# A change to a kernel

A Trainium2 kernel in Tile. Each change is traced through the code before it is run; then its result is given, and at the end why.

## The inputs

From the reference program:

~~~python
D_MODEL = 1024
BATCH = 1
SEQ = 2048
DEPTH = 1
EPS = 1e-6
N_HEADS_ATT = 8
N_KV_HEADS = 2
HEAD_DIM_ATT = 64
GROUP_SIZE = N_HEADS_ATT // N_KV_HEADS
WINDOW = 128
BLOCK = 128
N_HEADS_M = 4
HEAD_DIM_M = 128
CHUNK = 128
CONV_WIDTH = 3
ATT_Q = N_HEADS_ATT * HEAD_DIM_ATT
ATT_KV = N_KV_HEADS * HEAD_DIM_ATT
M_W = N_HEADS_M * HEAD_DIM_M
MIX_WIDTH = ATT_Q + M_W
N_GATES = 4 * N_HEADS_M
IN_SIZES = [ATT_Q, ATT_KV, ATT_KV, M_W, M_W, M_W, M_W, N_GATES]
IN_COLS = int(sum(IN_SIZES))
IN_SPLITS = [int(s) for s in np.cumsum(IN_SIZES)[:-1]]
D_FF = ((8 * D_MODEL // 3 + 255) // 256) * 256
N_MOD = 6
kernel_name = "hymba_style_attn_mlstm_encoder_layer"
_drawn_inputs = setup_inputs
def setup_inputs(seed: int = 0) -> dict:
    key = jax.random.key(seed)
    ks = jax.random.split(key, 20)
    nrm = lambda k, shape, scale: jax.random.normal(k, shape, jnp.float32) * scale
    gain = lambda k, shape: 1.0 + 0.02 * jax.random.normal(k, shape, jnp.float32)
    fb = jnp.linspace(3.0, 6.0, N_HEADS_M, dtype=jnp.float32)
    b_gates = jnp.concatenate([
        nrm(ks[8], (DEPTH, N_HEADS_M), 0.1),
        fb + nrm(ks[9], (DEPTH, N_HEADS_M), 0.1),
        nrm(ks[10], (DEPTH, N_HEADS_M), 0.1),
        fb + nrm(ks[11], (DEPTH, N_HEADS_M), 0.1),
    ], axis=-1)
    return {
        "x": nrm(ks[0], (BATCH, SEQ, D_MODEL), 1.0),
        "c": nrm(ks[1], (BATCH, D_MODEL), 1.0),
        "w_mod": nrm(ks[2], (DEPTH, D_MODEL, N_MOD * D_MODEL), D_MODEL ** -0.5),
        "b_mod": nrm(ks[3], (DEPTH, N_MOD * D_MODEL), 0.02),
        "g_norm1": gain(ks[4], (DEPTH, D_MODEL)),
        "w_in": nrm(ks[5], (DEPTH, D_MODEL, IN_COLS), D_MODEL ** -0.5),
        "conv_w": nrm(ks[6], (DEPTH, CONV_WIDTH, 2 * M_W), CONV_WIDTH ** -0.5),
        "conv_b": nrm(ks[7], (DEPTH, 2 * M_W), 0.02),
        "b_gates": b_gates,
        "sink": nrm(ks[12], (DEPTH, N_HEADS_ATT), 0.5),
        "g_attn_out": gain(ks[13], (DEPTH, ATT_Q)),
        "g_mlstm_out": gain(ks[14], (DEPTH, M_W)),
        "w_out": nrm(ks[15], (DEPTH, MIX_WIDTH, D_MODEL), MIX_WIDTH ** -0.5),
        "g_norm2": gain(ks[16], (DEPTH, D_MODEL)),
        "w_ffn_in": nrm(ks[17], (DEPTH, D_MODEL, 2 * D_FF), D_MODEL ** -0.5),
        "w_ffn_out": nrm(ks[18], (DEPTH, D_FF, D_MODEL), D_FF ** -0.5),
        "g_final": gain(ks[19], (D_MODEL,)),
    }
def setup_inputs(seed=0):
    import zlib
    import numpy as np
    out = dict(_drawn_inputs(seed))
    spreads = {}
    factors = {'g_norm1': 6.535,
     'conv_b': 200.0,
     'sink': 8.0,
     'g_attn_out': 63.798,
     'g_mlstm_out': 100.645,
     'g_norm2': 13.715,
     'g_final': 22.283}
    for name, (base, spread) in spreads.items():
        noise = np.random.default_rng([zlib.crc32(name.encode()), seed]).standard_normal(out[name].shape)
        drawn = base * np.exp(spread * noise) if base else spread * noise
        out[name] = __import__('jax').numpy.asarray(drawn.astype(out[name].dtype))
    for name, factor in factors.items():
        out[name] = (out[name] * factor).astype(out[name].dtype)
    return out
~~~

## The kernel

This version passes the check below. Parts that the changes do not touch are left out, as marked.

~~~python
import math
from collections import deque
from contextlib import ExitStack
from itertools import chain, islice
import concourse.bass as bass
import concourse.tile as tile
from concourse import mybir
from concourse.masks import make_identity
from concourse._compat import with_exitstack
F32 = mybir.dt.float32
F32R = mybir.dt.float32r
BF16 = mybir.dt.bfloat16
# ... lines 13 to 15 left out
MUL, ADD, SUB, MAX, MIN = ALU.mult, ALU.add, ALU.subtract, ALU.max, ALU.min
PSUM = bass.MemoryType.PSUM
DRAM = bass.MemoryType.DRAM
P = 128
T = 2048
D = 1024
KT = D // P
NT = T // P
NB = T // 512
DFF = 2816
HA, KV, HD = 8, 2, 64
HM = 4
# ... lines 28 to 31 left out
def hybrid_layer_kernel(
    ctx: ExitStack, tc: tile.TileContext,
    x, c, w_mod, b_mod, g_norm1, w_in, conv_w, conv_b, b_gates, sink,
    g_attn_out, g_mlstm_out, w_out, g_norm2, w_ffn_in, w_ffn_out, g_final, out,
):
    nc = tc.nc
    pe, dve, act, pool, sp = nc.tensor, nc.vector, nc.scalar, nc.gpsimd, nc.sync
# ... lines 39 to 41 left out
    cp = ctx.enter_context(tc.tile_pool(name="const", bufs=1))
    dp = ctx.enter_context(tc.tile_pool(name="dram", bufs=1, space=DRAM))
    pp = ctx.enter_context(tc.tile_pool(name="psum", bufs=2, space=PSUM))
    def bank(tag, name):
        return pp.tile([P, 512], F32, tag=tag, name=name, bufs={"g": 2, "a": 2, "b": 1, "c": 2, "d": 1}[tag])
    def mm3(o, lh, ll, rh, rl, first, last, skip=False):
        pe.matmul(o, lh, rh, start=first, stop=False, skip_group_check=skip)
        pe.matmul(o, lh, rl, start=False, stop=False, skip_group_check=skip)
        pe.matmul(o, ll, rh, start=False, stop=last, skip_group_check=skip)
    vst_d = dp.tile([T, KV, 2, HD], F32, name="vst_d")
    vaug_d = dp.tile([T, HM, 129], F32, name="vaug_d")
    qk_d = dp.tile([2, HM, NB, P, 512], F32, name="qk_d")
    qst_d = dp.tile([HA, P, T], F32, name="qst_d")
    kst_d = dp.tile([KV, 2, P, T], F32, name="kst_d")
# ... lines 56 to 63 left out
    ident = cp.tile([P, P], F32, name="ident")
    make_identity(nc, ident)
    ones_r = cp.tile([P, P], F32R, name="ones_r")
    dve.memset(ones_r.bitcast(F32), 1.0)
    ones = ones_r.bitcast(F32)
    cols = cp.tile([P, 112], F32, name="cols")
    sc_col = cp.tile([P, KT], F32, name="sc_col")
    mod = cp.tile([P, 6, KT], F32, name="mod")
    gs1 = cp.tile([P, KT], F32, name="gs1")
    gs2 = cp.tile([P, KT], F32, name="gs2")
    cvw = cp.tile([P, 3, KT], F32, name="cvw")
    cvb = cp.tile([P, KT], F32, name="cvb")
    gml = cp.tile([P, HM], F32, name="gml")
    O_G1, O_BM, O_G2, O_CB, O_CW, O_GA, O_GM, N_A, N_B = 0, 8, 56, 64, 72, 96, 100, 56, 48
    def rsqrt(pl, v, n, d, tag, bufs=2):
        vv, hh, yi, a = (pl.tile([P, n], dt, tag=tag + i, name=tag + i, bufs=bufs)
# ... lines 80 to 87 left out
        for _ in range(3):
# ... lines 89 to 94 left out
    def put_soon(k, f, *args):
        soon.append([k, f, args])
    def beat(k=1):
# ... lines 98 to 101 left out
        for _, f, args in sorted(due, key=lambda e: e[0]):
            f(*args)
    def pull(n=1):
        while n > 0:
# ... lines 106 to 108 left out
            elif next(fill[0], None) is None:
# ... lines 110 to 114 left out
        while any(f is g for f in fill):
            pull()
    def split(src, hi, lo):
        act.activation(hi, src, AF.Copy)
        dve.tensor_tensor(lo, src, hi.bitcast(F32), SUB)
    xs, s2s = ExitStack(), ExitStack()
    hp = ctx.enter_context(tc.tile_pool(name="big", bufs=1, side="left"))
    def big(i, name, shape=(P, 2, 512), dt=F32R):
        return hp.tile(list(shape), dt, tag=f"big{i}", name=name)
    class Kt:
        def __init__(self, n, name):
            self.t = [[big(8 * n + 4 * z + i, name) for i in range(4)] for z in range(2)]
# ... lines 127 to 129 left out
    def squares(pl, xt):
        ssq = pl.tile([P, 4], F32, tag="ssq", name="ssq")
        for i in range(4):
            square(pl, xt, i, ssq)
        return ssq
    def square(pl, xt, i, ssq):
        jk = pl.tile([P, D], BF16, tag="junk", name="junk", bufs=1)
        act.activation(jk, xt[i], AF.Square, accum_out=ssq[:, i:i + 1])
    def scaled(xt, r, on_act=False):
        for i in range(4):
            if on_act:
                act.activation(xt[i], xt[i], AF.Copy, scale=r[:, i:i + 1])
            else:
                dve.tensor_scalar(xt[i], xt[i], r[:, i:i + 1], None, MUL)
    def turned(t, xt, k, tag, gs, shift):
        ps = bank(tag, "trn")
        for i in range(4):
            pe.transpose(ps[:, i * P:(i + 1) * P], xt[i][:, k * P:(k + 1) * P], ident)
        act.activation(t, ps, AF.Identity, bias=shift[:, k:k + 1], scale=gs[:, k:k + 1])
    def turned_split(pl, xt, k, gs, shift, dst):
        t = pl.tile([P, 512], F32, tag="ntmp", name="ntmp", bufs=2)
        turned(t, xt, k, "bd"[k % 2], gs, shift)
        dve.tensor_copy(dst(0, k), t)
        dve.tensor_tensor(dst(1, k), t, dst(0, k).bitcast(F32), SUB)
    wm_slots = deque(range(8, 16))
    def load_mod(m, z):
        r = []
        for k in range(0, KT, 2):
            w = big(wm_slots[0], "wmod", (P, 2, 512), F32)
            wm_slots.rotate(-1)
            sp.dma_start(w, w_mod[k * P:(k + 2) * P, m * D + z * 512:m * D + (z + 1) * 512]
# ... lines 161 to 195 stand in the diff
        wslots.rotate(-1)
        r = pl.tile([P, D], F32, tag="wraw", name="wraw", bufs=1)
        v = lambda t: t.rearrange("p (a b) -> p a b", a=KT)
        sp.dma_start(v(r), w_in[:, c0:c0 + P].rearrange("(k p) c -> p k c", p=P))
        yield None
        hi = pl.tile([P, D], F32R, tag=f"w{i}h", name="whi", bufs=1)
        lo = pl.tile([P, D], F32R, tag=f"w{i}l", name="wlo", bufs=1)
        act.activation(hi, r, AF.Copy)
        for u in range(4):
            q = slice(u * 256, (u + 1) * 256)
            pool.tensor_tensor(lo[:, q], r[:, q], hi[:, q].bitcast(F32), SUB)
            yield v(hi), v(lo)
    def proj_cols(c0):
        *_, w = cols_steps(c0)
        return w
    ready, coming = deque(), deque()
    def next_cols():
        w = ready.popleft()
        if coming and not ready:
            g = cols_steps(coming.popleft())
            put_soon(6, next, g)
            for u in range(3):
                put_soon(40 + 5 * u, next, g)
            put_soon(55, lambda: ready.append(next(g)))
        return w
    maskb = cp.tile([P, 2, P], F32, name="maskb")
    s1 = xs.enter_context(tc.tile_pool(name="sx", bufs=2, side="left", reuse_waits="tile"))
    with tc.tile_pool(name="sw", bufs=2, side="right", reuse_waits="tile") as sw:
        hand, pre = ExitStack(), ExitStack()
        others = {getattr(mybir.EngineType, e) for e in ("DVE", "Activation", "Pool", "SP")}
        hand.enter_context(tc.manual_schedule(engines={mybir.EngineType.PE}))
# ... lines 227 to 233 stand in the diff
            r = []
            for i in range(4):
                t = (big(20 + 4 * n + i, "xt", (P, D), F32) if n in (1, 2) else
                     s1.tile([P, D], F32, tag="x4", name="xt", bufs=4))
                sp.dma_start(t, x[(4 * n + i) * P:(4 * n + i + 1) * P, :])
                r.append(t)
            return r
        xts = [load_x(0)]
        wm = {(m, 0): load_mod(m, 0) for m in (1, 0)}
        ps = bank("a", "colps")
        pe.transpose(ps[:, :KT], c8, ident[:KT, :KT])
        cc8 = s1.tile([P, KT], F32, name="cc8", bufs=1)
        th = s1.tile([P, KT], F32, name="th", bufs=1)
        dve.tensor_copy(cc8, ps[:, :KT])
# ... lines 248 to 253 stand in the diff
            dve.tensor_copy(cols[:, o:o + n], ps[:, :n])
        columns_of(0, 0, N_A)
        dve.memset(maskb, 0.0)
        pool.affine_select(maskb[:, 0, :], maskb[:, 0, :], pattern=[[1, P]], compare_op=ALU.is_ge,
                           fill=NEG, base=0, channel_multiplier=-1)
# ... lines 259 to 265 stand in the diff
        BD = (slice(0, 4), slice(4, 8))
        def scales(z):
            dve.scalar_tensor_tensor(gs1[:, BD[z]], mod[:, 1, BD[z]], 1.0, cols[:, O_G1 + 4 * z:O_G1 + 4 * z + 4], ADD, MUL)
        def load_nat(z):
            w4 = w_in[z * 512:(z + 1) * 512].rearrange("(k p) c -> p k c", p=P)
            r = [big(16 + 4 * z, "wnr", (P, 4, 144), F32)] + [big(17 + 4 * z + i, "wnr", (P, 2, 512), F32) for i in range(2)]
            sp.dma_start(r[0][:, :, 0:128], w4[:, :, C_VA:C_VA + 128])
            sp.dma_start(r[0][:, :, 128:144], w4[:, :, C_G:C_G + 16])
            for i in range(2):
                sp.dma_start(r[1 + i], w4[:, 2 * i:2 * i + 2, C_VM:C_VM + 512])
            return r
# ... lines 277 to 286 stand in the diff
        def nat_lo(k):
            dve.tensor_tensor(wl[:, k, 144:], nat_part(k), wh[:, k, 144:].bitcast(F32), SUB)
        def norm1(n, xt):
            hT.append(Kt(n, f"hT{n}"))
            if n > 1:
                scaled(xt, rsqrt(s1, ssq2 if n == 2 else squares(s1, xt), 4, D, "rs"))
            yield True
            for k in range(KT):
                turned_split(s1, xt, k, gs1, mod[:, 0, :], hT[n])
                yield True
        wrow = deque(["big24", "big25", "big26", "big27"])
        def mod_row(m):
            for z in range(2):
                acc = sw.tile([P, 512], F32, tag="macc", name="macc", bufs=1)
                if m == 2:
                    br = s1.tile([1, 512], F32, tag="mrow", name="brow", bufs=1)
                    sp.dma_start(br, b_mod[:, m * D + z * 512:m * D + (z + 1) * 512])
                for k in range(0, KT, 2):
                    w = (hp if "b" in wrow[0] else sw if "m" in wrow[0] else wp).tile([P, 2, 512], F32, tag=wrow[0], name="wmod", bufs=1)
# ... lines 306 to 308 left out
                    for i in range(2):
                        if k + i == 0:
                            dve.tensor_scalar(acc, w[:, 0, :], sc_col[:, 0:1], None, MUL)
                        else:
                            dve.scalar_tensor_tensor(acc, w[:, i, :], sc_col[:, k + i:k + i + 1], acc, MUL, ADD)
                hi = sw.tile([P, 512], F32R, tag="macch", name="macch", bufs=1)
                lo = sw.tile([P, 512], F32R, tag="maccl", name="maccl", bufs=1)
                split(acc, hi, lo)
                yield True
                ps = bank("c", "modrow")
# ... lines 319 to 321 left out
                    dve.tensor_tensor(br, ps[:1, :], br, ADD)
                    sp.dma_start(gate_d[0:1, z * 512:(z + 1) * 512], br)
                    continue
                row = sw.tile([P, 512], F32, tag="macch", name="mrow", bufs=1)
                act.activation(row, ps, AF.Copy)
                for k in range(4):
                    rk = row[:, k * P:(k + 1) * P]
                    dve.tensor_tensor_reduce(out=rk, in0=rk, in1=ident, op0=MUL, op1=ADD, scale=1.0, scalar=0.0,
                                             accum_out=mod[:, m, 4 * z + k:4 * z + k + 1])
            if m != 2:
                o = O_BM + m * KT
                dve.tensor_tensor(mod[:, m, :], mod[:, m, :], cols[:, o:o + KT], ADD)
        def nat_mm(n, i, pa, pv, ks):
            for o, cs in ((pa[:, :NA], slice(0, NA)), (pv[:, :NV], slice(NA, NA + NV))):
                for k in ks:
                    lh, ll = (hT[n](s, k, slice(i * P, (i + 1) * P)) for s in (0, 1))
                    mm3(o, lh, ll, wh[:, k, cs], wl[:, k, cs], k == 0, k == KT - 1)
# ... lines 339 to 351 stand in the diff
            tps[k] = ps = bank("bd"[k % 2], "trn")
            for i in range(4):
                pe.transpose(ps[:, i * P:(i + 1) * P], x0[i][:, k * P:(k + 1) * P], ident)
        def turn(k):
            t = s1.tile([P, 512], F32, tag="ntmp", name="ntmp", bufs=2)
            act.activation(t, tps.pop(k), AF.Identity, bias=mod[:, 0, k:k + 1], scale=gs1[:, k:k + 1])
            act.activation(h0(0, k), t, AF.Copy)
            tps[k] = t
        def low(k):
            dve.tensor_tensor(h0(1, k), tps.pop(k), h0(0, k).bitcast(F32), SUB)
# ... lines 362 to 466 stand in the diff
                w_first = proj_cols(C_KM)
            for i in range(4):
                tt = 4 * n + i
                if tt < 3:
                    pa, pv = ops[i]
                else:
                    pa, pv = bank("g", "pa"), bank("a", "pv")
                ev = EVERY[n][i]
                if tt == 7:
                    columns_of(1, N_A, N_B)
# ... lines 477 to 483 stand in the diff
                    deque(nrm, 0)
                    wrow = deque(["w1h", "w1l", "wm0", "wm1"])
                    xs.close()
# ... lines 487 to 493 stand in the diff
                dve.tensor_tensor(vs[:, :, 1, :], pav, vs[:, :, 0, :].bitcast(F32), SUB)
                dve.tensor_tensor(gn[:, :, :, :, tt], pa[:, 128:144].rearrange("p (d y h) -> p y d h", d=2, y=2), bgv, ADD)
# ... lines 496 to 505 stand in the diff
    rT, wT, eT, dec = (s2.tile([P, P], F32, name=n, bufs=1) for n in ("rT", "wT", "eT", "dec"))
    def proj_mm(ps, w, n):
        for k in range(KT):
            for i in range(3):
                pe.matmul(ps, w[i == 2][:, k, :], hT[n](i == 1, k), start=(k == 0 and i == 0),
                          stop=(k == KT - 1 and i == 2))
                yield True
    def conv_tile(j, h):
        w = next_cols()
        kk = j * HM + h
        w0, w1, w2 = (cvw[:, i, kk:kk + 1] for i in range(3))
        edge = s2.tile([P, 2 * NB], F32, tag="edge", name="edge")
        prev = None
        def sides(a, ps):
            dve.scalar_tensor_tensor(a[:, 1:], ps[:, :511], w0, a[:, 1:], MUL, ADD)
            dve.scalar_tensor_tensor(a[:, :511], ps[:, 1:], w2, a[:, :511], MUL, ADD)
# ... lines 522 to 526 left out
        for n in range(NB):
            ps = bank("g", "gps")
# ... lines 529 to 531 left out
            act.activation(edge[:, 2 * n:2 * n + 2], ps[:, 0:512:511], AF.Copy)
# ... lines 533 to 540 left out
    def qk_att(pl, tags, j):
        w = next_cols()
        for n in range(NB):
            ps = bank("g", "gps")
            yield from proj_mm(ps, w, n)
            ts = slice(n * 512, (n + 1) * 512)
            if tags is None:
                t = pl.tile([P, 2, 512], F32R, tag="mamm"[n % 2 * 2:][:2], name="qhl")
                hi, lo = t[:, 0], t[:, 1]
            else:
                hi = pl.tile([P, 512], F32R, tag=tags[0][0], name="qhi", bufs=tags[0][1])
                lo = pl.tile([P, 512], F32R, tag=tags[1][0], name="qlo", bufs=tags[1][1])
            s = 0.125 if j < 4 else 1.0
            act.activation(hi, ps, AF.Copy, scale=s)
            put_soon(6, dve.scalar_tensor_tensor, lo, ps, s, hi.bitcast(F32), MUL, SUB)
            at = 8
            for i in range(2):
                rs = slice(i * 64, (i + 1) * 64)
                for y, t in enumerate((hi, lo)):
# ... lines 560 to 564 left out
    def o_tiles(heads, blocks, ws_):
        if not ws_:
            ws_.extend(proj_cols(C_OM + h * P) for h in heads)
        for n in blocks:
            for h, w in zip(heads, ws_):
                ps = bank("g", "gps")
                yield from proj_mm(ps, w, n)
                pl, tag = oslots[0]
                oslots.rotate(-1)
                t = pl.tile([P, 512] if tag == "oth" else [P, 2, 512], F32, tag=tag, name="oth", bufs=1)
# ... lines 575 to 583 left out
    def load_v(h, n):
        va = s2.tile([P, 4, 129], F32, tag="mv", name="mv", bufs=2)
        sp.dma_start(va, vaug_d[n * 512:(n + 1) * 512, h, :].rearrange("(c p) d -> p c d", p=P))
        return va
# ... lines 588 to 593 left out
    def mlstm(h, nb, nf, last):
        DS = float(128 ** -0.5)
        row = lambda d, cc: d * 64 + h * NT + cc
        cb = s2.tile([P, NT, 129], F32, tag="cb", name="cb", bufs=1)
        eTv = eT.rearrange("p (d r) -> p d r", d=2)
        def load_bc(cc):
            bc = s2.tile([P, 4, P], F32, tag="bc", name="bc", bufs=3)
            sp.dma_start(bc.rearrange("p j t -> p (j t)"), bc_d[h, cc].rearrange("j t -> (j t)").partition_broadcast(P))
            return bc
        kns = {}
        def k_chunk(k_c, va_c, d, cc):
            kn = kns.get(cc)
            if kn is None:
                tp = bank("a", "ktp")
                pe.transpose(tp[:, :P], k_c, ident)
                kn = kns[cc] = s2.tile([P, P], F32, tag=f"kn{cc}", name="kn", bufs=1)
                act.activation(kn, tp[:, :P], AF.Copy)
            vw = s2.tile([P, 129], F32, tag="vw", name="vw", bufs=4)
            rr = row(d, cc)
            act.activation(vw, va_c, AF.Copy, scale=wT[:, rr:rr + 1])
            return kn, vw
        def kv_mm(kn, vw, tag="a"):
            kvp = bank(tag, "kvp")
# ... lines 617 to 622 left out
        def decays(cc):
            for d in range(2):
                rr = row(d, cc)
# ... lines 626 to 628 left out
        blk.update(last)
        for cc in list(range(NT - 1, 0, -1)) + [0, 0, 0]:
# ... lines 631 to 640 left out
            if cc:
                todo.append((cc, *k_chunk(blk[n][0][:, i * P:(i + 1) * P], blk[n][1][:, i, :], 1, cc)))
                pull(nb - nb // 2)
            if len(todo) > 2 or (todo and not cc):
# ... lines 645 to 648 left out
                else:
                    rr = row(1, c_)
# ... lines 651 to 657 left out
        def scores(cc):
# ... lines 659 to 661 left out
            qt, kt, va = blk[n]
            q_c, k_c, va_c = qt[:, i * P:(i + 1) * P], kt[:, i * P:(i + 1) * P], va[:, i, :]
            s = bank("bd"[cc % 2], "sps")
            pe.matmul(s[:, :P], k_c, q_c, start=True, stop=True)
            sc = s2.tile([P, 2, P], F32, tag="sc", name="sc")
            dve.scalar_tensor_tensor(sc, s[:, :P].unsqueeze(1).to_broadcast([P, 2, P]), DS, ngs.pop(cc), MUL, MUL)
            kv = k_chunk(k_c, va_c, 0, cc) if cc < NT - 1 else None
            qs = s2.tile([P, 2, P], F32, tag="qs", name="qs")
            pool.tensor_tensor(qs, q_c.unsqueeze(1).to_broadcast([P, 2, P]), bcs.pop(cc)[:, 2:4, :], MUL)
# ... lines 671 to 677 left out
        def state(cc, kv):
# ... lines 679 to 683 left out
            else:
                rr = row(0, cc)
                dve.scalar_tensor_tensor(cn, cf, dec[:, rr:rr + 1], kvp[:, :129], MUL, ADD)
        def products(cc, sc, qs, va_c):
            n, i = divmod(cc, 4)
            num = bank("c", "num").rearrange("p (d w) -> p d w", d=2)
# ... lines 690 to 697 left out
            hst, ssq = out_[n]
# ... lines 699 to 705 left out
            put_soon(4, lambda: act.activation(jk, hst[:, i, :], AF.Square, accum_out=ssq[:, i:i + 1]))
            if i == 3:
                put_soon(8, scaled_rows, hst, ssq)
                later.append([10 if n == NB - 1 and h + 1 < HM else 5, lambda: store(n, hst)])
        def scaled_rows(hst, ssq):
            r = rsqrt(s2, ssq, 4, P, "mr")
            pool.tensor_tensor(hst, hst, r.unsqueeze(2).to_broadcast([P, 4, P]), MUL)
        def store(n, hst):
            tp = bank("a", "htp")
            for i in range(4):
                pe.transpose(tp[:, i * P:(i + 1) * P], hst[:, i, :], ident)
            og = s2.tile([P, 512], F32, tag="og", name="og", bufs=1)
            act.activation(og, tp, AF.Copy, scale=gml[:, h:h + 1])
            put_soon(4, sp.dma_start, mxm_d[n, :, :, h], og.rearrange("p (c t) -> p c t", c=4))
        for cc in range(NT + 1):
            tick()
            if cc == NT - 3 and h + 1 < HM:
                last = load_last(h + 1)
# ... lines 724 to 733 left out
        return last
    def att_loads(bi, kv):
        k0, k1 = max(0, bi - 1), min(NT - 1, bi + 1)
        nk = k1 - k0 + 1
        ks = slice(k0 * P, (k1 + 1) * P)
# ... lines 739 to 741 left out
        sp.dma_start(kk[:, :, :nk * P].bitcast(F32), kst_d[kv, :, :, ks].rearrange("z p t -> p z t"))
        v = s3.tile([P, 3, P], F32R, tag="av", name="av", bufs=4)
        sp.dma_start(v[:, :nk, :].bitcast(F32), vst_d[ks, kv].rearrange("(n p) z d -> p n (z d)", p=P))
        return bi, kv, nk, (k0 - bi + 1) * P, q, kk, v
    class Unit:
# ... lines 747 to 752 left out
        def score(self, g):
            h, NK = self.kv * 4 + g, self.NK
            s = bank("abaa"[g], "as")
# ... lines 756 to 762 left out
            self.p.append(p)
        def normalize(self, alone):
# ... lines 765 to 769 left out
            for g in range(4):
                p = self.p[g][:, :self.NK]
                if alone and g % 2:
                    act.activation(p, p, AF.Copy, scale=dn[:, g:g + 1])
                else:
                    pool.tensor_scalar(p, p, dn[:, g:g + 1], 0.0, MUL, ADD)
        def transpose(self, i):
            if i >= self.nk:
                return
            tp = bank("bcc"[i], "atp")
            for g in range(4):
                pe.transpose(tp[:, g * P:(g + 1) * P], self.p[g][:, i * P:(i + 1) * P], ident)
# ... lines 782 to 784 left out
            self.pt.append((hi, lo))
        def values(self, i):
            if i >= self.nk:
                return
            if i == 0:
                self.o = bank("d", "ao")
# ... lines 791 to 793 left out
            if i == self.nk - 1:
                t = s3.tile([64, 512], F32, tag="at", name="at")
                act.activation(t, self.o[64:128, :], AF.Copy)
# ... lines 797 to 801 left out
    def gt(name, w=1):
        t = gbig[:, next(free), :P]
        return t if w == 1 else t[:, :w]
    def gates():
        ps = bank("c", "gps")
        gnf = gn.rearrange("p y d h c -> p y (d h c)")
        for y in range(2):
            pe.transpose(ps[:, y * P:(y + 1) * P], gnf[:, y, :], ident)
# ... lines 810 to 815 left out
        act.activation(fg, ps[:, P:2 * P], AF.Copy)
        act.activation(ig, ps[:, :P], AF.Copy)
# ... lines 818 to 835 left out
        dve.tensor_tensor_scan(b[lo_], ones[lo_], l[lo_], 0.0, MUL, ADD)
        dve.tensor_tensor_scan(b[hi_, ::-1], ones[hi_, ::-1], l[hi_, ::-1], 0.0, MUL, ADD)
        yield 36
        dve.tensor_reduce(out=pick, in_=ident.rearrange("p (q c) -> p q c", c=NT), axis=mybir.AxisListType.X, op=ADD)
        for sl, o in ((lo_, spot[lo_]), (hi_, spot[hi_, ::-1])):
            dve.tensor_reduce(out=o, in_=ident[sl].rearrange("p (q c) -> p c q", c=NT), axis=mybir.AxisListType.X, op=ADD)
        dve.tensor_copy(rowm, ident[:8, :8].unsqueeze(2).to_broadcast([8, 8, NT]))
# ... lines 843 to 851 left out
        ps = bank("c", "rps")
# ... lines 853 to 864 left out
        dve.tensor_tensor(rx, rowm, rw[:, 2].unsqueeze(1).to_broadcast([8, 8, NT]), MUL)
        yield 102
        ps = bank("c", "cps")
        pe.matmul(ps[:, :2 * NT], rowm.rearrange("q r c -> q (r c)"), rw[:, :2].rearrange("q j c -> q (j c)"), start=True, stop=True)
        pe.matmul(ps[:, P:2 * P], ones[:8, :], rx.rearrange("q r c -> q (r c)"), start=True, stop=True)
# ... lines 870 to 874 left out
        act.activation(dec[:, :64], ps[:, P:P + 64], AF.Copy)
        act.activation(q4(dec[:, 64:])[:, :, ::-1], q4(ps[:, P + 64:2 * P]), AF.Copy)
# ... lines 877 to 890 left out
        ps = bank("c", "gps2")
        for j, s in enumerate((r, wr, em)):
            pe.transpose(ps[:, j * P:(j + 1) * P], s, ident)
        for j, o in enumerate((rT, wT, eT)):
# ... lines 895 to 901 left out
    def w_out_gate(c_):
        gb = (wp.tile([P, 2, 256], F32, tag="oth", name="gb", bufs=1) if c_ else
              s2.tile([P, 2, 256], F32, tag="og", name="gb", bufs=1))
        for m in range(2):
            sp.dma_start(gb[:, m, :], gate_d[0, m * 512 + c_ * 256:m * 512 + (c_ + 1) * 256].partition_broadcast(P))
        return gb
    def w_out_ops():
        at_ = [(c_, k) for c_ in range(2) for k in range(4)]
        ready, gb = deque([w_out_load(*at_[0])]), [w_out_gate(0)]
        ready.append(w_out_load(*at_[1]))
        gb.append(w_out_gate(1))
        out_ = ()
        for n, (c_, k) in enumerate(at_):
# ... lines 915 to 925 left out
            if 0 < n < len(at_) - 1:
                ready.append(w_out_load(*at_[n + 1]))
# ... lines 928 to 943 left out
    due = [0, next(steps[1])]
# ... lines 945 to 952 left out
    for i in range(2 * 96 + 60):
        for j, g in enumerate(steps):
            while due[j] <= i:
                due[j] = next(g)
        if i == 150:
            t = s2.tile([P, 512], F32, tag="og", name="mqk", bufs=1)
            sp.dma_start(t, qk_d[1, 0, NB - 1])
            last = {NB - 1: (t, load_v(0, NB - 1))}
        if i == 222:
            last[NB - 2] = load_qk(0, 1, NB - 2), load_v(0, NB - 2)
# ... lines 963 to 965 left out
    first = [qk_att(s2, tags2, j) for j in (4, 0, 1, 2)]
    fill.extend(first)
    def o_first():
        yield from o_tiles((0,), range(NB), [next_cols()])
    fill.append(o_first())
    oslots.append((wp, "oth"))
    for h in range(HM):
# ... lines 973 to 975 left out
        last = mlstm(h, 3, 11, last)
    for _ in range(6):
        tick()
        pull(5)
    for g in first:
        finish_fill(g)
    win.close()
    assert len(fill) == 1 and not later
    s2s.close()
# ... lines 985 to 990 left out
    sp.dma_start(skb, sink[0].partition_broadcast(P))
# ... lines 992 to 1003 left out
    TO = [4 * n + i for n in BO for i in range(4)]
# ... lines 1005 to 1008 left out
    def start_wo(u):
        hl = [[big(4 * u + 2 * z + i, "wo") for i in range(2)] for z in range(2)]
        wo.append(hl)
        for i in range(2):
            sp.dma_start(hl[1][i].bitcast(F32), wo_d[u, 2 * i:2 * i + 2].rearrange("k p t -> p k t"))
    def finish_wo(u):
        for hi, lo in zip(*wo[u]):
            act.activation(hi, lo.bitcast(F32), AF.Copy)
            dve.tensor_tensor(lo, lo.bitcast(F32), hi.bitcast(F32), SUB)
    class Pair:
        def __init__(self, p):
            self.tt = TO[2 * p]
            self.pl = m1 if p % 2 else mx if p else w0
            self.ops, self.order = {}, deque((0, 1, 4, 3, 2, 5, 6) if p else range(7))
        def load_a(self):
            self.a = self.pl.tile([P, 2, 4, P], F32, tag="ma", name="ma", bufs=1)
            sp.dma_start(self.a.rearrange("p i k t -> p (i k) t"),
                         mxa_d.rearrange("n (k p) t -> (n k) p t", p=P)[4 * self.tt:4 * self.tt + 8].rearrange("a p t -> p a t"))
        def load_m(self):
            self.m = self.pl.tile([P, 2, 4, P], F32, tag="mm", name="mm", bufs=1)
            sp.dma_start(self.m, mxm_d[self.tt // 4, :, self.tt % 4:self.tt % 4 + 2])
        def load_gate(self):
            self.og = wp.tile([P, 2, 4, P], F32, tag="wraw", name="og", bufs=1)
            sp.dma_start(self.og, og_d[self.tt // 4, :, self.tt % 4:self.tt % 4 + 2])
        def square(self, i, sq):
            act.activation(sq, self.a[:, i], AF.Square)
            pool.tensor_tensor(sq[:, 0:2], sq[:, 0:2], sq[:, 2:4], ADD)
            pool.tensor_tensor(sq[:, 0], sq[:, 0], sq[:, 1], ADD)
        def diagonal(self, r, dg):
            self.dg = dg
            for i in range(2):
                dve.tensor_scalar(dg[:, i], ident, r[:, i:i + 1], None, MUL)
        def scale(self):
            rb = bank("c", "arb")[:, :256].rearrange("p (i t) -> p i t", i=2)
            for i in range(2):
                pe.matmul(rb[:, i], ones, self.dg[:, i], start=True, stop=True)
            self.a11, self.a21, self.a12, self.a22 = (t[:, i].rearrange("p k t -> p (k t)") for t in (self.a, self.m) for i in range(2))
            self.s2, self.t1, self.t4 = None, self.a11, self.a12
            for k in range(4):
                dve.scalar_tensor_tensor(self.a[:, :, k], self.a[:, :, k], cols[:, O_GA + k:O_GA + k + 1], rb, MUL, MUL)
# ... lines 1049 to 1054 left out
        def s1(self):
# ... lines 1056 to 1058 left out
        def hi(self):
# ... lines 1060 to 1062 left out
            act.activation(self.ops[u][:, 0, :], self.f, AF.Copy)
# ... lines 1064 to 1069 left out
    def columns(ps, i, sq):
        pe.matmul(ps[:, i:i + 1], sq[:, 0], ones[:, 0:1], start=True, stop=True)
# ... lines 1072 to 1097 left out
    order = [(bi, kv) for kv in range(KV) for bi in range(NT)]
# ... lines 1099 to 1101 left out
    for s_ in range(len(order) + 2):
# ... lines 1103 to 1115 left out
        if s_ + 2 < len(order):
            ahead.append(att_loads(*order[s_ + 2]))
# ... lines 1118 to 1125 left out
        if s_ > 20:
            next(chain0, None)
# ... lines 1128 to 1130 left out
    assert next(chain0, None) is None and len(wo) == 2
    finish_wo(0)
    finish_wo(1)
    s3s.close()
    mx = mxs.enter_context(tc.tile_pool(name="mx", bufs=2, side="right", reuse_waits="tile"))
    mring = deque([(mx, "m0"), (mx, "m1")] + [(wp, f"w{i}{z}") for i in (1, 0) for z in "hl"]
                  + [(hp, f"big{i}") for i in range(28, 32)])
    oslots.append((mx, "mm"))
    def mring_tile(name):
        pl, tag = mring[0]
        mring.rotate(-1)
        return pl.tile([P, 2, 512], F32R, tag=tag, name=name, bufs=1)
    def load_xr(tt):
        xr = mx.tile([P, D], F32, tag="xr", name="xr", bufs=5)
        sp.dma_start(xr, x[tt * P:(tt + 1) * P, :])
# ... lines 1146 to 1150 left out
    def out_proj(pr, xr, after):
        M0, M1 = slice(0, 512), slice(512, 1024)
        b1, b2, b5 = bank("g", "ops"), bank("c", "ops"), bank("a", "ops")
        for u, (ps, first, i, m) in enumerate(((b1, True, 0, M0), (b2, True, 0, M0), (b1, False, 0, M1), (b5, True, 1, M1),
                                               (b1, False, 1, M1), (b5, False, 0, M1), (b1, False, 1, M0))):
            w, (hi, lo) = pr.ops[u], wo[u]
            for k in range(4):
                ks = slice(k * P, (k + 1) * P)
                mm3(ps, w[:, 0, ks], w[:, 1, ks], hi[k // 2][:, k % 2, :], lo[k // 2][:, k % 2, :],
                    first and k == 0, k == 3, True)
                if k == 3:
                    dve.tensor_tensor(xr[i][:, m], xr[i][:, m], ps, ADD)
                    if u > 4:
                        i = u - 5
                        sp.dma_start(x1_d[(pr.tt + i) * P:(pr.tt + i + 1) * P, :], xr[i])
# ... lines 1166 to 1171 left out
    xr = [load_xr(nxt.tt)]
    sq = w1.tile([P, 2, 4, P], F32, tag="msq", name="msq", bufs=1)
    for i in range(2):
        nx2.square(i, sq[:, i])
    pull(8)
    ps = bank("a", "aps")
    for i in range(2):
        pe.matmul(ps[:, i:i + 1], nxt.t[:, 2 + i], ones[:, 0:1], start=True, stop=True)
# ... lines 1180 to 1192 left out
    nxt.s1()
# ... lines 1194 to 1202 left out
    xr.append(load_xr(nxt.tt + 1))
# ... lines 1204 to 1207 left out
    nx2.s1()
# ... lines 1209 to 1211 left out
    for _ in range(2):
        nxt.both()
    for hi, lo in zip(*wo[4]):
        act.activation(hi, lo.bitcast(F32), AF.Copy)
# ... lines 1216 to 1219 left out
    class Rows:
        def __init__(self, p, xr):
            self.xr, self.z, self.cs = xr, p // 2, slice(p % 2 * 256, p % 2 * 256 + 256)
            self.ssq = xd.tile([P, 2], F32, tag="ssq", name="ssq")
            self.t, self.n = [], 0
        def square(self, i):
            jk = xd.tile([P, D], BF16, tag="junk", name="junk", bufs=1)
            act.activation(jk, self.xr[i], AF.Square, accum_out=self.ssq[:, i:i + 1])
# ... lines 1228 to 1236 left out
        def turn(self, k):
            t = self.new()
            ps = bank("bd"[self.n % 2], "trn")
            self.n += 1
            for j in range(4):
                pe.transpose(ps[:, j * P:(j + 1) * P], self.xr[j % 2][:, (k + j // 2) * P:(k + j // 2 + 1) * P], ident)
            for j in range(2):
                act.activation(t[:, j * 256:j * 256 + 256], ps[:, j * 256:j * 256 + 256], AF.Identity,
                               bias=mod[:, 3, k + j:k + j + 1], scale=gs2[:, k + j:k + j + 1])
            return t
# ... lines 1247 to 1283 left out
    def norm2(hh, z, tags, lead):
# ... lines 1285 to 1290 left out
        for _ in range(lead):
            yield True
        ssq = xp.tile([P, 4], F32, tag="ssq", name="ssq")
# ... lines 1294 to 1341 left out
    def ring_tile(name, shape=(P, 2, 512)):
        pl, tag = ring[0]
        ring.rotate(-1)
        return pools[pl].tile(list(shape), F32R, tag=tag, name=name, bufs=1)
# ... lines 1346 to 1359 left out
    def weights(raw, early=False, add=pool):
        g, a21, a22 = raw
        a11, a12 = g[:, :512], g[:, 512:]
        ws_ = {}
        def part(n, f):
            t = ws_[n] = ring_tile(n)
            act.activation(t[:, 0, :], f, AF.Copy)
            dve.tensor_tensor(t[:, 1, :], f, t[:, 0, :].bitcast(F32), SUB)
# ... lines 1368 to 1386 left out
        yield [ws_[n] for n in ("A11", "A12", "S2", "S1", "S3", "S4", "A22")]
# ... lines 1388 to 1392 left out
    for p in range(NPR):
        cur, nxt, nx2, xr0 = nxt, nx2, nx3, xr
        prev, rows, at = rows, None, 8 + int(bool(put_off)) if p else 20
        after = lambda u: None
# ... lines 1397 to 1406 left out
        for i in range(28):
# ... lines 1408 to 1422 left out
            if p == 0:
# ... lines 1424 to 1431 left out
                if i == 22:
                    w0s.close()
                    xd = xds.enter_context(tc.tile_pool(name="xd", bufs=2, side="left", reuse_waits="tile"))
# ... lines 1435 to 1481 left out
    xp = ctx.enter_context(tc.tile_pool(name="xp", bufs=2, side="left", reuse_waits="tile"))
    with tc.tile_pool(name="ff", bufs=1, side="right", reuse_waits="tile") as ff:
        NJ = DFF // P
        def ot(name, shape=(P, 512), dt=F32):
# ... lines 1486 to 1493 left out
        def pair(hh, j, ws_, hop, after=lambda u: None, then=lambda u: None, turn=False):
            add = dve if turn else pool
            def prod(u, ps, first=False):
                w, (hi, lo) = ws_[u], hop[u]
                for k in range(4):
                    ks = slice(k * P, (k + 1) * P)
# ... lines 1500 to 1562 left out
        def gate2():
            row = lambda n, dt=F32: ff.tile([P, D], dt, tag="xt", name=n, bufs=4)
            wr, acc, br = [row("wmod") for _ in range(2)], row("macc"), row("brow")
# ... lines 1566 to 1594 left out
        for n, (hh, j) in enumerate(units[:-1]):
            ws_, turn = nxt_w, n == NJ - 1
# ... lines 1597 to 1628 left out
        def from_ring(rg, name, shape):
            pl, tag = rg[0]
            rg.rotate(-1)
            return pools[pl].tile(list(shape), F32R, tag=tag, name=name, bufs=4 if tag == "xt" else 1)
# ... lines 1633 to 1669 left out
        def op_w(u, k):
            x0, x1_, y = (W2[b].get(k) for b in range(3))
# ... lines 1672 to 1717 left out
        def load_gfb():
            for m in range(2):
                gfb.append(ff.tile([P, 512], F32, tag="sf", name="gfb", bufs=2))
# ... lines 1721 to 1738 left out
        def square(z, m, o):
            jk = xp.tile([P, D], BF16, tag="junk", name="junk", bufs=1)
            act.activation(jk[:, M[m]], z[:, M[m]], AF.Square, accum_out=o)
        def row1(i):
            tt = TO[8 * (i // 4) + 4 + i % 4]
# ... lines 1744 to 1746 left out
            ssq = xp.tile([P, 2], F32, tag="fssq", name="fssq")
# ... lines 1748 to 1761 left out
        def evac(u, i, ps):
            if u == "A11":
                ra.append(big(16 + i, "ra", (P, D), F32))
            if u == "S3":
                rb.append(big(24 + i, "rb", (P, D), F32) if i < 4 else ff.tile([P, D], F32, tag="xt", name="rb", bufs=4))
# ... lines 1767 to 1776 left out
            else:
                row0_half(i, 0, ps)
                tt = TO[8 * (i // 4) + i % 4]
# ... lines 1780 to 1827 left out
def kernel(**inputs):
# ... lines 1829 to 1835 left out
    for name in _INS:
        a = _np.ascontiguousarray(inputs[name])
        arrays[f"in_{name}_dram"] = a
        args.append(nc.dram_tensor(f"in_{name}_dram", a.shape, _mybir.dt.from_np(a.dtype), kind="ExternalInput").ap())
    for i, (shape, dtype) in enumerate(_OUTS):
        dt = _mybir.dt.from_np(_np.dtype(dtype))
        args.append(nc.dram_tensor(f"out_{i}_dram", shape, dt, kind="ExternalOutput").ap())
# ... lines 1843 to 1847 left out
~~~

## The check

Each version is built for the chip and then run in the instruction-level simulator with its race detector on. The run must end, and the outputs must be finite and agree with the reference within bounds. A version can fail by a data race, a semaphore race, a deadlock, NaN or inf, wrong values, a read of memory that it has not written, or a refusal by the build. The simulator fills memory that was never written with NaN and refuses most reads of bytes that still belong to an earlier tile. Tile gives a tile its slot at its first write; tiles of one tag take their slots in the order in which the code first writes them, while other ready work may be reordered; a deadlock over slots is found when the kernel is built.

## Change 1, to the kernel above

~~~diff
--- before.py
+++ after.py
@@ -161,35 +161,15 @@
                          .rearrange("(k p) c -> p k c", p=P))
             r.append(w)
         return r
-    def mod_sum(pl, m, z, ws_, n_pe):
-        acc = pl.tile([P, 512], F32, tag="macc", name="macc")
-        for k in range(n_pe, KT):
-            w = ws_[k // 2][:, k % 2, :]
-            if k == n_pe:
-                dve.tensor_scalar(acc, w, sc_col[:, k:k + 1], None, MUL)
-            else:
-                dve.scalar_tensor_tensor(acc, w, sc_col[:, k:k + 1], acc, MUL, ADD)
-        yield True
-        if n_pe:
-            ps = bank("b", "modrow")
-            for k in range(n_pe):
-                pe.matmul(ps[:1, :], sc_col[:, k:k + 1], ws_[k // 2][:, k % 2, :], start=k == 0, stop=False)
-            pe.matmul(ps[:1, :], ones[:, 0:1], acc, start=False, stop=True)
-            row = pl.tile([1, 512], F32, tag="mrow", name="mrow", bufs=1)
-            act.activation(row, ps[:1, :], AF.Copy)
-            ps = bank("c", "modps")
-            for k in range(4):
-                pe.matmul(ps[:, k:k + 1], row[:, k * P:(k + 1) * P], ones[:1, 0:1], start=True, stop=True)
-        else:
-            ps = bank("g", "modps")
-            for k in range(4):
-                pe.matmul(ps[:, k:k + 1], acc[:, k * P:(k + 1) * P], ones[:, 0:1], start=True, stop=True)
-        yield True
-        mod_bias(m, z, ps)
-        yield True
+    NC = 96
+    def by_col(ps, w, rhs, first, last):
+        for j in range(4):
+            pe.matmul(ps[:, j * NC:(j + 1) * NC], w[:, j * P:(j + 1) * P], rhs, start=first and j == 0, stop=last,
+                      skip_group_check=True)
     def mod_bias(m, z, ps):
         o = O_BM + m * KT + 4 * z
-        dve.tensor_tensor(mod[:, m, 4 * z:4 * z + 4], ps[:, :4], cols[:, o:o + 4], ADD)
+        v = ps[:, :4 * NC].rearrange("p (j n) -> p j n", n=NC)[:, :, 0]
+        dve.tensor_tensor(mod[:, m, 4 * z:4 * z + 4], v, cols[:, o:o + 4], ADD)
     wslots = deque()
     def cols_steps(c0):
         pl, i = wslots[0]
@@ -227,7 +207,7 @@
         pre.enter_context(tc.manual_schedule(engines=others))
         c8 = s1.tile([8, P], F32, name="c8", bufs=1)
         rows = [s1.tile([n, P], F32, name="rows", bufs=1) for n in (N_A, N_B)]
-        sp.dma_start(c8, c.rearrange("o (a b) -> (o a) b", b=P))
+        act.dma_start(c8, c.rearrange("o (a b) -> (o a) b", b=P))
         for src, o, n in ((g_norm1, O_G1, 8), (b_mod, O_BM, 48)):
             act.dma_start(rows[0][o:o + n, :], src.rearrange("o (a b) -> (o a) b", b=P))
         def load_x(n):
@@ -248,6 +228,8 @@
         act.activation(th, cc8, AF.Tanh, scale=0.5)
         dve.scalar_tensor_tensor(sc_col, th, 1.0, cc8, ADD, MUL)
         dve.tensor_scalar(sc_col, sc_col, 0.5, None, MUL)
+        scb = big(7, "scb", (P, KT, NC), F32)
+        pool.tensor_copy(scb, sc_col.unsqueeze(2).to_broadcast([P, KT, NC]))
         def columns_of(z, o, n):
             ps = bank("ad"[z], "colps")
             pe.transpose(ps[:, :n], rows[z], ident[:n, :n])
@@ -259,7 +241,6 @@
         pool.affine_select(maskb[:, 1, :], maskb[:, 1, :], pattern=[[-1, P]], compare_op=ALU.is_ge,
                            fill=NEG, base=0, channel_multiplier=1)
         bg = sw.tile([P, 16], F32, name="bg", bufs=1)
-        act.dma_start(bg, b_gates[0].partition_broadcast(P))
         NA, NV = 272, 384
         wh = sw.tile([P, KT, NA + NV], F32R, name="wnh", bufs=1)
         wl = sw.tile([P, KT, NA + NV], F32R, name="wnl", bufs=1)
@@ -277,10 +258,12 @@
         def nat_part(k):
             r = wn[k // 4]
             return r[1 + k % 4 // 2][:, k % 2]
-        def nat_hi(z):
-            act.activation(wh[:, BD[z], :144], wn[z][0], AF.Copy)
-            for k in range(4 * z, 4 * z + 4):
-                act.activation(wh[:, k, 144:], nat_part(k), AF.Copy)
+        def nat_hi(z, ks=range(-1, 4)):
+            for k in ks:
+                if k < 0:
+                    act.activation(wh[:, BD[z], :144], wn[z][0], AF.Copy)
+                else:
+                    act.activation(wh[:, 4 * z + k, 144:], nat_part(4 * z + k), AF.Copy)
         def small_lo(z):
             ks = BD[z]
             dve.tensor_tensor(wl[:, ks, :144], wn[z][0], wh[:, ks, :144].bitcast(F32), SUB)
@@ -339,13 +322,13 @@
                     yield True
         wn = [load_nat(0)]
         wm[1, 1] = load_mod(1, 1)
+        wm[0, 1] = load_mod(0, 1)
         wn.append(load_nat(1))
-        wm[0, 1] = load_mod(0, 1)
         xts += [load_x(1), load_x(2)]
+        sp.dma_start(bg, b_gates[0].partition_broadcast(P))
         for src, o, n in ((g_norm2, O_G2, 8), (conv_b, O_CB, 8), (conv_w[0], O_CW, 24), (g_attn_out, O_GA, 4), (g_mlstm_out, O_GM, 4)):
             sp.dma_start(rows[1][o - N_A:o - N_A + n, :], src.rearrange("o (a b) -> (o a) b", b=P))
         hT.append(Kt(0, "hT0"))
-        ms = {m: mod_sum(s1, m, 0, wm[m, 0], 4 * m) for m in (1, 0)}
         x0, h0 = xts[0], hT[0]
         tps = {}
         def trn(k):
@@ -362,105 +345,119 @@
         def prods(k, tiles):
             for i in tiles:
                 deque(nat_mm(0, i, *ops[i], (k,)), 0)
-        def part_sum(acc, m, ks):
+        accs = {}
+        def part(m, z, *ks):
             for k in ks:
-                w = wm[m, 1][k // 2][:, k % 2, :]
-                if k == 0:
+                w = wm[m, z][k // 2][:, k % 2, :]
+                if (m, z) not in accs:
+                    accs[m, z] = acc = s1.tile([P, 512], F32, tag="macc", name="macc")
                     dve.tensor_scalar(acc, w, sc_col[:, k:k + 1], None, MUL)
                 else:
+                    acc = accs[m, z]
                     dve.scalar_tensor_tensor(acc, w, sc_col[:, k:k + 1], acc, MUL, ADD)
-        def by_col(acc):
-            ps = bank("d", "modps")
-            for k in range(4):
-                pe.matmul(ps[:, k:k + 1], acc[:, k * P:(k + 1) * P], ones[:, 0:1], start=True, stop=True)
-            return ps
+        def wide(ps, m, z, ks, first=True):
+            for k in ks:
+                by_col(ps, wm[m, z][k // 2][:, k % 2, :], scb[:, k, :], first and k == ks[0], False)
+        def total(ps, m, z):
+            by_col(ps, accs[m, z], ones[:, :NC], False, True)
+        def warm(n, src):
+            for _ in range(n):
+                pe.matmul(wps[:, :P], ident, src, start=True, stop=True)
+        wps = bank("c", "warm")
         ssq = squares(s1, x0)
+        warm(5, x0[3][:, :P])
         r = rsqrt(s1, ssq, 4, D, "rs")
-        next(ms[1])
+        pm = {m: bank("g", "modps") for m in (1, 0)}
         scaled(x0, r, True)
-        next(ms[0])
-        next(ms[1])
+        wide(pm[1], 1, 0, (0, 1, 2, 3))
+        part(1, 0, 4, 5, 6, 7)
+        total(pm[1], 1, 0)
+        part(0, 0, 0, 1)
         trn(0)
         trn(1)
-        nat_hi(0)
-        next(ms[0])
-        next(ms[1])
+        mod_bias(1, 0, pm[1])
+        wide(pm[0], 0, 0, (2, 3))
+        part(0, 0, 4, 5, 6)
+        wide(pm[0], 0, 0, (7,), False)
+        nat_hi(0, (-1,))
+        total(pm[0], 0, 0)
+        mod_bias(0, 0, pm[0])
+        scales(0)
         small_lo(0)
+        warm(8, ones)
+        nat_hi(0, (0,))
+        turn(0)
         nat_lo(0)
-        next(ms[0])
-        scales(0)
+        low(0)
+        nat_hi(0, (1,))
+        turn(1)
         nat_lo(1)
-        nat_lo(2)
+        low(1)
         ops = {i: (bank("gga"[i], "pa"), bank("acc"[i], "pv")) for i in range(3)}
-        acc = [s1.tile([P, 512], F32, tag="macc", name="macc") for _ in range(2)]
-        turn(0)
-        low(0)
-        nat_lo(3)
         trn(2)
         prods(0, (0,))
-        turn(1)
-        low(1)
-        part_sum(acc[0], 1, (0,))
+        nat_hi(0, (2, 3))
+        part(1, 1, 0, 1)
         trn(3)
         prods(0, (1, 2))
         turn(2)
+        nat_lo(2)
         low(2)
-        part_sum(acc[0], 1, (1, 2))
+        part(1, 1, 2, 3)
         prods(1, (0,))
+        turn(3)
+        nat_lo(3)
+        low(3)
         trn(4)
         prods(1, (1, 2))
-        turn(3)
-        low(3)
-        part_sum(acc[0], 1, range(3, KT))
+        part(1, 1, 4, 5)
         prods(2, range(3))
+        ps = {m: bank("d" if m else "c", "modps") for m in (1, 0)}
+        wide(ps[1], 1, 1, (6, 7))
+        total(ps[1], 1, 1)
+        part(0, 1, *range(6))
+        mod_bias(1, 1, ps[1])
+        wide(ps[0], 0, 1, (6, 7))
+        total(ps[0], 0, 1)
         nat_hi(1)
-        ssq1, ssq2 = (s1.tile([P, 4], F32, tag="ssq", name="ssq") for _ in range(2))
-        for i in range(3):
-            square(s1, xts[1], i, ssq1)
-        ps = by_col(acc[0])
-        part_sum(acc[1], 0, range(4))
-        mod_bias(1, 1, ps)
-        prods(3, range(2))
-        part_sum(acc[1], 0, range(4, KT))
-        ps = by_col(acc[1])
-        prods(3, (2,))
         small_lo(1)
         nat_lo(4)
-        mod_bias(0, 1, ps)
+        mod_bias(0, 1, ps[0])
         scales(1)
+        prods(3, range(3))
+        ssq1, ssq2 = (s1.tile([P, 4], F32, tag="ssq", name="ssq") for _ in range(2))
+        square(s1, xts[1], 0, ssq1)
+        turn(4)
         trn(5)
-        turn(4)
+        low(4)
         nat_lo(5)
-        low(4)
         prods(4, (0,))
+        turn(5)
         trn(6)
+        low(5)
+        square(s1, xts[1], 1, ssq1)
+        nat_lo(6)
+        prods(4, (1, 2))
+        turn(6)
+        trn(7)
+        low(6)
+        nat_lo(7)
+        square(s1, xts[1], 2, ssq1)
+        prods(5, range(3))
         square(s1, xts[1], 3, ssq1)
-        turn(5)
-        nat_lo(6)
-        low(5)
-        prods(4, (1, 2))
-        trn(7)
-        nat_lo(7)
+        turn(7)
+        prods(6, range(3))
         r1 = rsqrt(s1, ssq1, 4, D, "rs")
-        turn(6)
-        low(6)
-        turn(7)
         low(7)
         scaled(xts[1], r1)
-        prods(5, range(3))
-        for i in range(4):
-            square(s1, xts[2], i, ssq2)
-        pre.close()
         gn = cp.tile([P, 2, 2, HM, NT], F32, name="gn")
         bgv = bg.rearrange("p (d y h) -> p y d h", d=2, y=2)
         vecs = iter(())
-        EVERY = ((0, 0, 0, 2), (8, 8, 8, 8), (2, 0, 0, 0), (0, 0, 0, 0))
+        EVERY = ((0, 0, 0, 2), (0, 6, 5, 5), (2, 0, 0, 0), (0, 0, 0, 0))
         for n in range(NB):
             if n + 1 < NB:
                 nrm = norm1(n + 1, xts[n + 1])
                 next(nrm)
-            if n == 0:
-                xts.append(load_x(3))
             if n == 1:
                 vecs = mod_row(2)
             if n + 1 == NB:
@@ -477,7 +474,7 @@
                     dve.tensor_scalar(cvw, cols[:, O_CW:O_CW + 24].rearrange("p (j k) -> p j k", j=3), 0.5, None, MUL)
                     dve.tensor_scalar(cvb, cols[:, O_CB:O_CB + KT], 0.5, None, MUL)
                     dve.tensor_scalar(gml, cols[:, O_GM:O_GM + HM], 0.5, None, MUL)
-                for j, _ in enumerate(nat_mm(n, i, pa, pv, range(6 if tt < 3 else 0, KT))):
+                for j, _ in enumerate(nat_mm(n, i, pa, pv, range(7 if tt < 3 else 0, KT))):
                     if ev and j % ev == ev - 1:
                         next(nrm, None)
                 if tt == 8:
@@ -487,7 +484,7 @@
                     wp = ctx.enter_context(tc.tile_pool(name="w", bufs=1, side="left", reuse_waits="tile"))
                     wslots.extend([(wp, 0), (wp, 1)])
                     vecs = chain.from_iterable(mod_row(m) for m in (3, 4))
-                vs = sw.tile([P, KV, 2, HD], F32R, tag="vs", name="vs", bufs=1)
+                vs = sw.tile([P, KV, 2, HD], F32R, tag="vs", name="vs")
                 va = sw.tile([P, HM, 129], F32, tag="va", name="va")
                 pav = pa[:, :128].rearrange("p (k d) -> p k d", k=KV)
                 act.activation(vs[:, :, 0, :], pav, AF.Copy)
@@ -496,10 +493,15 @@
                 act.activation(va[:, 0, :128], pa[:, 144:272], AF.Copy)
                 act.activation(va[:, 1:, :128], pv[:, :384].rearrange("p (h d) -> p h d", d=128), AF.Copy)
                 pool.memset(va[:, :, 128:129], 1.0)
+                sp.dma_start(vst_d[tt * P:(tt + 1) * P], vs.bitcast(F32))
+                sp.dma_start(vaug_d[tt * P:(tt + 1) * P], va)
                 if tt < 9 or tt % 2 == 0:
                     next(vecs, None)
-                sp.dma_start(vst_d[tt * P:(tt + 1) * P], vs.bitcast(F32))
-                sp.dma_start(vaug_d[tt * P:(tt + 1) * P], va)
+                if tt == 3:
+                    xts.append(load_x(3))
+                    for j in range(4):
+                        square(s1, xts[2], j, ssq2)
+                    pre.close()
         deque(vecs, 0)
         dve.scalar_tensor_tensor(gs2, mod[:, 4, :], 1.0, cols[:, O_G2:O_G2 + KT], ADD, MUL)
     s2 = s2s.enter_context(tc.tile_pool(name="s2", bufs=2, side="right", reuse_waits="tile"))
~~~

### Trace

1. The hunks in diff order.
 - `mod_sum` is removed. `NC = 96` and `by_col` arrive, and `mod_bias` reads a strided column of PSUM.
 - The `c8` load moves from `sp` to `act`.
 - `scb` is added on tag big7, shape [128, 8, 96] F32, filled by `pool`.
 - The `bg` load moves from `act` to `sp`, after the x loads.
 - `nat_hi` takes a list of pieces.
 - `load_mod(0, 1)` goes before `load_nat(1)`, and `ms` goes.
 - The opening is rewritten: `part`, `wide`, `total`, `warm`, PSUM tiles `wps` (c), `pm` (g, g), `ops` (g, g, a with a, c, c) and `ps` (d and c).
 - `EVERY` changes, `load_x(3)` and `pre.close()` move to tt == 3, and `nat_mm` starts at 7.
 - `vs` takes the pool's two buffers, and its stores precede `next(vecs)`.

2. `by_col`: do four column groups fit one bank? They take 4 × 96 = 384 fp32 of 512. `start=first and j == 0` sets the flag on the first group only. The Trainium skill's PSUM page says such a matmul clears the written-bits of the whole bank on its quadrants, so groups j = 1 to 3 find clear bits and overwrite, and later matmuls add. For `pm[1]`, `wide` with k = 0..3 begins at k = 0 with the flag; k = 1 adds, k = 3 adds, and `total` adds with `first` False. Correct.

3. Does each sum contain all eight k?
 - (1,0): wide 0–3, part 4–7.
 - (0,0): part 0, 1, 4, 5, 6; wide 2, 3, then 7 with `first=False`.
 - (1,1): part 0–5, wide 6, 7.
 - (0,1): part 0–5, wide 6, 7.
 Each k appears once. `total` multiplies the SBUF `acc` columns by `ones[:, :NC]`, summing over partitions. `mod_bias` takes column 0 of each group, at 0, 96, 192 and 288, giving [128, 4]. Nothing is lost here.

4. `scb`: 8 × 96 × 4 = 3072 bytes in a slot whose other tiles are 2 × 512 × 4 = 4096. `pool` reads `sc_col` and writes SBUF, both legal for it. Who else owns big7? `Kt(0)` has z = 1, i = 3, that is big7, the low halves of k = 6, 7. Its first write is `low(6)`, after the last `wide` in code. Tag order is `scb` first, then that tile, so the slot is handed over cleanly.

5. `nat_hi(0, ...)` pieces: -1, 0, 1, (2, 3). `small_lo(0)` follows -1, `nat_lo(0)` follows 0, `nat_lo(1)` follows 1, and `nat_lo(2)` and `nat_lo(3)` follow (2, 3). For z = 1 the default covers -1..3 before `small_lo(1)`. `prods(0, ...)` needs `wh`/`wl` at k = 0, written earlier. Every source precedes its read.

6. `macc`: four accumulators over two slots of `s1`. The third, (1,1), comes after `total(pm[0], 0, 0)` reads the second and long after the first is read. The fourth, (0,1), comes after that. No shortage. `nat_mm` from 7: `prods` ran k = 0 to 6 for tiles 0–2, and the loop does 7, which carries `stop`. Consistent.

7. PSUM tags, with bufs g 2, a 2, b 1, c 2, d 1.
 - g: `pm[1]`, `pm[0]` are read by `mod_bias` before `ops` write g. They close.
 - a: the two column transposes, then `ops[0]` pv and `ops[2]` pa. They close.
 - b and d: `trn(k)` alternates b for even and d for odd, and each bank is freed by `turn(k)`. `trn(3)` on d is freed by `turn(3)`, before `ps[1]` takes d. `mod_bias(1, 1, ps[1])` frees it before `trn(5)`. `trn(4)` holds b until `turn(4)`.

8. Tag c in first-write order.
 - `wps` is first written in `warm(5, ...)` and last touched in `warm(8, ones)`. It is never read, and its slot can go after that.
 - `bank("acc"[1], "pv")` is c and `bank("acc"[2], "pv")` is c. Both are first written by `prods(0, (1, 2))`, through `nat_mm` with `pv[:, :NV]`. They take the two c slots, one of them that of `wps`.
 - The fourth is from `ps = {m: bank("d" if m else "c", "modps") for m in (1, 0)}`: m = 0 gives c. Its first write is `wide(ps[0], 0, 1, (6, 7))`.

9. Can the fourth c tile get a slot? It needs `ops[1]` pv or `ops[2]` pv to be finished. After `prods(2, range(3))` these hold partial sums for k = 0..2. Further writes are `prods(3, ...)` through `prods(6, ...)` and k = 7 in the token-tile loop, and the reads are `act.activation(va[:, 1:, :128], pv[:, :384]...)` for tt = 1 and tt = 2. All stand after `wide(ps[0], ...)` in the code.

10. Could scheduling put those later instructions first? `hand.enter_context(tc.manual_schedule(engines={mybir.EngineType.PE}))` puts the PE in manual order, so `wide(ps[0], ...)` stands ahead of `prods(3, ...)`. Even freed from that order, tiles 0–2 need k = 4: `prods(4)` reads h0 from `turn(4)`, which uses `mod[:, 0, 4:5]` and `gs1` column 4. `mod_bias(0, 1, ps[0])` writes the former, and it reads the very tile awaiting a slot. So the release of either c slot depends on `ps[0]`, and `ps[0]` depends on that release. This is a cycle with no alternative order. The removed code placed both `by_col` results in d, so it never asked for a third c bank at this point.

11. Remaining places, briefly. `load_x(3)` at tt == 3 precedes `norm1(3)`, which starts in the n == 2 trip. `xts[0]` has had its last reader in `trn(7)`, so its four x4 slots are free. The `bg` load stands on `sp` ahead of the first `gn` add, and the tile dependency orders that. Two `vs` buffers add 2 × 64 × 2 × 4 = 1024 bytes per partition; the space total cannot be formed from the printed lines. Tile derives the waits of the moved DMAs.

12. Weighing: the arithmetic, written-bit use and tile lifetimes elsewhere hold. The c tag needs three live banks with two slots, on every schedule, and the slot cycle is met at the build before any run. The forecast is a deadlock over PSUM slots found while building.

Verdict before the run: it deadlocks (chance of passing: 3 in 100).

### Result

The version deadlocked.

~~~text
DeadlockException: Deadlock detected!
Tile modps_433 (needed by I-454, InstMatmult from kernel.py::167) is waiting for a slot of tag 'c' of pool 'psum' (bufs=2); all of that tag's slots are held by pv_341, pv_343.
Tile wmod_908 (needed by I-909, InstDMACopy from kernel.py::290) is waiting for a slot of tag 'big24' of pool 'big' (bufs=1); all of that tag's slots are held by xt_189.
Tile wmod_912 (needed by I-913, InstDMACopy from kernel.py::290) is waiting for a slot of tag 'big25' of pool 'big' (bufs=1); all of that tag's slots are held by xt_191.
Tile wmod_916 (needed by I-917, InstDMACopy from kernel.py::290) is waiting for a slot of tag 'big26' of pool 'big' (bufs=1); all of that tag's slots are held by xt_193.
Tile wmod_920 (needed by I-921, InstDMACopy from kernel.py::290) is waiting for a slot of tag 'big27' of pool 'big' (bufs=1); all of that tag's slots are held by xt_195.
Tile brow_1012 (needed by I-1013, InstDMACopy from kernel.py::286) is waiting for a slot of tag 'mrow' of pool 'sx' (bufs=1); all of that tag's slots are held by brow_906.
Tile wmod_1551 (needed by I-1552, InstDMACopy from kernel.py::290) is waiting for a slot of tag 'wm0' of pool 'sw' (bufs=1); all of that tag's slots are held by wmod_1401.
Tile wmod_1555 (needed by I-1556, InstDMACopy from kernel.py::290) is waiting for a slot of tag 'wm1' of pool 'sw' (bufs=1); all of that tag's slots are held by wmod_1405.
If the tiles on a line above must be live at the same time, raise bufs= for their tag or give some of them another tag.
  line 1845, in kernel: with _tile.TileContext(nc) as tc:
~~~

## Trying a fix

Steps 8 to 10 already found this fault: `modps_433`, written by I-454, is `ps[0]`, and `pv_341` and `pv_343` are the half-summed `pv` banks of `ops[1]` and `ops[2]` holding both c slots. The `"c"` in the `ps` dictionary sets it off. A repair needs another bank; d is free after `mod_bias(1, 1, ps[1])`.

~~~diff
--- before.py
+++ after.py
@@ -413,5 +413,5 @@
         part(1, 1, 4, 5)
         prods(2, range(3))
-        ps = {m: bank("d" if m else "c", "modps") for m in (1, 0)}
+        ps = {m: bank("d", "modps") for m in (1, 0)}
         wide(ps[1], 1, 1, (6, 7))
         total(ps[1], 1, 1)
~~~

Tag d now passes from `trn(3)` to `ps[1]`, `ps[0]` and `trn(5)`. Each predecessor's last reader, `turn(3)`, `mod_bias(1, 1, ps[1])` or `mod_bias(0, 1, ps[0])`, stands before the next first write, so one slot is enough. Tag c keeps only `wps` and the two `pv` tiles. The TensorE now waits for `mod_bias(1, 1, ps[1])`, which needs none of its later work. The remaining risk is a fault later in the build or run that the deadlock hid, perhaps in left-out lines. Chance of passing: 83 in 100.

The patched version passed the check.

The run confirms the cure: the patched version built and passed the check, though it was not run on a chip. With the patch, `wide(ps[0], 0, 1, (6, 7))` waits for the read of `ps[1]` by `mod_bias(1, 1, ps[1])`, and `trn(5)` waits for the read of `ps[0]` by `mod_bias(0, 1, ps[0])`; the column sums stay as the change made them. The forecast's "Tag c keeps only `wps` and the two `pv` tiles" holds for the opening alone: later code takes `bank("c", "modrow")`.

## Why change 1 failed

The deciding rule is in the code, `"c": 2`, together with the order of first writes: once both slots are held, a new tile gets none until a tile that holds one is finished, and a sum still accumulating is not finished. Before the change, both late sums took `d` one after the other, each read by `mod_bias` before the next user of the bank.

On a chip. The build stops while the instructions are being ordered, so no program exists and nothing reaches a chip.

The trace in hindsight. Steps 8 to 10 decided it, and they hold: the fourth `c` tile in write order, held up by two tiles that are still accumulating, with `turn(4)` depending on it.

Recounted: after `prods(2, range(3))` the `pv` tiles hold k = 0 to 2; each of the four sums has eight k; `scb` has 3072 bytes; `vs` grows by 1024.

Step 4's mapping of `low(6)` to big7 rests partly on the left-out accessor of `Kt`. Step 11 left the space sum open; the patched version passed with both `vs` buffers in place, so the space sufficed there.

To carry over. When a change gives a PSUM tile a tag, count the earlier tiles of that tag that still have a write or a read to come at its first write. If they hold every slot, check that at least one of them can have its last use without waiting for the new tile, whether through data or through an engine's fixed order.
